# A change to a kernel

A Trainium2 kernel in raw Bass. Each change is traced through the code before it is run; then its result is given, and at the end why.

## The inputs

From the reference program:

~~~python
D_MODEL = 2048
BATCH = 1
SEQ = 256
DEPTH = 2
CTX_LEN = 256
GRID_W = 64
Q_BLOCK = 128
ROPE_THETA = 10000.0
EPS = 1e-6
GQA_HEADS = 8
GQA_KV_HEADS = 2
GQA_GROUP = GQA_HEADS // GQA_KV_HEADS
GQA_HEAD_DIM = 128
GQA_WIDTH = GQA_HEADS * GQA_HEAD_DIM
MLA_HEADS = 8
MLA_NOPE_DIM = 128
MLA_ROPE_DIM = 64
MLA_QK_DIM = MLA_NOPE_DIM + MLA_ROPE_DIM
MLA_V_DIM = 128
MLA_Q_RANK = 512
MLA_KV_RANK = 512
MLA_WIDTH = MLA_HEADS * MLA_V_DIM
D_MIX = GQA_WIDTH + MLA_WIDTH
IN_SIZES = (GQA_WIDTH, GQA_KV_HEADS * GQA_HEAD_DIM, GQA_KV_HEADS * GQA_HEAD_DIM, GQA_WIDTH,
            MLA_Q_RANK, MLA_KV_RANK, MLA_ROPE_DIM, MLA_WIDTH)
D_IN = GQA_WIDTH + 2 * GQA_KV_HEADS * GQA_HEAD_DIM + GQA_WIDTH + MLA_Q_RANK + MLA_KV_RANK + MLA_ROPE_DIM + MLA_WIDTH
D_POOL = D_MODEL // 2
D_ATTN = D_MODEL // 2
D_MIX_2 = D_POOL + D_ATTN
POOL_WINDOWS = (2, 4, 8, 16)
N_POOL_GROUPS = len(POOL_WINDOWS)
POOL_GROUP = D_POOL // N_POOL_GROUPS
DIFF_HEAD_DIM = 64
ROPE_BASE = 10000.0
def setup_inputs(seed=0):
    out = dict(first_inputs(seed))
    for name, value in second_inputs(seed + 1).items():
        if name != "x":
            out[name + "_2"] = value
    return out
def setup_inputs(seed=0):
    import zlib
    import numpy as np
    out = dict(_drawn_inputs(seed))
    spreads = {}
    factors = {'ctx': 3.554,
     'b_ada': 8.0,
     'norm_g': 8.0,
     'q_gain': 8.0,
     'k_gain': 8.0,
     'cq_gain': 8.0,
     'ckv_gain': 8.0,
     'w_uq': 3.374,
     'norm_w_2': 3.827,
     'pool_scale_2': 5.988,
     'q_norm_w_2': 8.0,
     'k_norm_w_2': 8.0,
     'lambda_q1_2': 3.451,
     'lambda_k1_2': 8.0,
     'lambda_k2_2': 7.483,
     'subln_w_2': 35.187}
    for name, (base, spread) in spreads.items():
        noise = np.random.default_rng([zlib.crc32(name.encode()), seed]).standard_normal(out[name].shape)
        drawn = base * np.exp(spread * noise) if base else spread * noise
        out[name] = __import__('jax').numpy.asarray(drawn.astype(out[name].dtype))
    for name, factor in factors.items():
        out[name] = (out[name] * factor).astype(out[name].dtype)
    return out
~~~

## The kernel

This version passes the check below. Parts that the changes do not touch are left out, as marked.

~~~python
# ... lines 1 to 4 stand in the diff
P = 128
D = 2048
KC = D // P
S = 256
T = 2 * S
HEADS = 8
HD = 128
KV_HEADS = 2
# ... lines 13 to 15 left out
LAYERS = 4
# ... lines 17 to 19 left out
PAD = 8
# ... lines 21 to 24 left out
GF = 256
ADA_UNIT = 2048
ADA_ROWS = 3 * D // P
ADA_BLOCKS = 3 * D // 512
ADA_FIRST = 8
ADA_QUADS = LAYERS * ADA_BLOCKS
ADA_RING = 6
OPEN_UNITS = 4 * (ADA_FIRST + 1)
ADA_SPANS = ((0, 2),) + tuple((layer, part) for layer in range(1, LAYERS) for part in range(3))
# ... lines 34 to 39 left out
BY_QUARTER = tuple((j, s) for s in range(4) for j in range(2))
PAIRED = ((0, 0), (1, 0), (0, 1), (1, 1), (0, 2), (0, 3), (1, 2), (1, 3))
IN_TURN = tuple((j, s) for j in range(2) for s in range(4))
LAT = slice(S, T)
# ... lines 44 to 49 stand in the diff
                        "knorm", "att", "qk", "sub", "perm", "step", "xsq"), 0)
    def add(kind, **kw):
# ... lines 52 to 60 stand in the diff
        at["ada"] += ada
        at["sq"] += sum(1 for h in range(2 * pairs) if squares(name, h))
        if evac in ("copy", "res"):
            at["fd"] += 2 * pairs
        else:
            at["fa"] += 2 * pairs
            at["tfull"] += 2 * pairs
        if evac == "res":
            at["xsq"] += 2 * pairs - 1
        if sub:
            at["sub"] += HEADS
    def attention(layer, comps, scale, slots, both, wide=False):
# ... lines 73 to 82 left out
    def all_stages(groups):
        return {4 * g + s: (kind, j, s) for g, (kind, j) in groups.items() for s in range(4)}
# ... lines 85 to 88 left out
    at["ada"] += ADA_FIRST
    for layer in range(LAYERS):
        both = layer % 2 == 0
        toks = ALL if both else LAT
        if layer > 0:
            add("root", layer=layer)
# ... lines 95 to 113 stand in the diff
                at["root"] += 1
                at["apply"] += RC
            count_ranks()
            for name, groups, t, turn in (("cq", [("QN", g, "feat") for g in range(4)]
                                           + [("QR", g, "feat") for g in range(2)], toks, ()),
                                          ("ckv", [("KN", g, "feat") for g in range(4)]
                                           + [("VM", g, "tok") for g in range(4)], ALL,
                                           (("KR", 0), ("QR", 0), ("QR", 1), ("QR", 2), ("QR", 3)))):
                add("short", name=name, layer=layer, toks=t, evac=groups, turn=turn,
                    ranks="ckv" if name == "cq" else None)
                at["slot"] += len(groups)
                at["group"] += len(groups)
                at["fd"] += len(groups)
                at["perm"] += len(turn)
                if name == "cq":
# ... lines 129 to 150 stand in the diff
    phases[-1]["end"] = dict(at)
    return phases
def squares(name, group):
    return name in ("q", "k") or (name == "kv" and group == 0)
def build(nc, dram, out):
    PH = plan_phases()
    SLOTS = PH[-1]["end"]["slot"]
    ctx = ExitStack()
    with ctx:
        cursor = [(nc.sbuf_base + 31) // 32 * 32]
        def place(name, shape, dt=F32, at=None):
# ... lines 162 to 184 left out
        Q = place("mix_a", [P, HEADS, T])
        G = place("mix_b", [P, HEADS, T])
# ... lines 187 to 190 left out
        ada_w = place("ada_w", [P, 2, ADA_UNIT])
# ... lines 192 to 205 left out
        pool_v = place("pool_values", [P, 2, PAD + S + PAD])
# ... lines 207 to 220 left out
        B = ctx.enter_context(nc.psum_tensor("turned", [P, 512], F32))
        AD = ctx.enter_context(nc.psum_tensor("modulation", [P, 512], F32))
        def sem(name):
            return ctx.enter_context(nc.semaphore(name))
        raw_landed = [sem(f"raw_landed{i}") for i in range(RAW)]
        ada_landed = [sem(f"ada_landed{i}") for i in range(ADA_RING)]
        high_done, low_done = sem("high_done"), sem("low_done")
        slot_used = sem("slot_used")
# ... lines 229 to 231 left out
        ada_used, ada_rowed = sem("ada_used"), sem("ada_rowed")
        ada_col, ada_ready = sem("ada_col"), sem("ada_ready")
# ... lines 234 to 245 left out
        tr_done, pt_done, o_done, o_read = sem("tr_done"), sem("pt_done"), sem("o_done"), sem("o_read")
        sub_sq, sub_sum, sub_root, sub_normed = sem("sub_sq"), sem("sub_sum"), sem("sub_root"), sem("sub_normed")
        y_high, y_low = sem("y_high"), sem("y_low")
# ... lines 249 to 252 left out
        ends = {e: sem(f"phase_end_{e}") for e in ("pe", "act", "dve")}
        own_act, own_dve, own_pool = sem("own_act"), sem("own_dve"), sem("own_pool")
        block = ctx.enter_context(nc.Block())
# ... lines 256 to 263 stand in the diff
            if pi > 0 and (ph["kind"] in HANDED or ph.get("sync")):
                for s in ends.values():
                    eng.wait_ge(s, pi)
        def rounds(ph, body):
            for i in range(ph["pairs"]):
                body(i)
        def columns_ready(layer, parts):
            return ADA_FIRST if layer == 0 and parts == 2 else \
                ADA_FIRST + ADA_SPANS.index((layer, parts - 1)) + 1
        def span_of(quad):
            return (quad - ADA_FIRST) // 4, (quad - ADA_FIRST) % 4
        FREE = []
        na = nd = 2
        for ph in PH:
# ... lines 278 to 288 left out
        for ph in PH:
# ... lines 290 to 299 left out
        for ph in PH:
# ... lines 301 to 306 left out
        for e, layer in enumerate(sorted(v[0] for v in SWAPS.values())):
            SWAP_DMAS.append(SWAP_DMAS[-1] + (2 if layer < 2 else 8))
        PARTS, n_parts = [], 0
        for ph in PH:
# ... lines 311 to 328 left out
        swapped = pool_s[:, :, 0:S]
        def opens(ph, i):
# ... lines 331 to 343 stand in the diff
                split(PH[pi + 1]["at"]["slot"] + beside[t])
        def slot_plan(ph, i):
            if opens(ph, i):
                return BY_QUARTER
            return PAIRED if ph["ahead"] and i == 0 else IN_TURN
# ... lines 349 to 363 left out
        def _(sp):
            ws, was = dram["w_slots"], dram["ada_slots"]
            def slot(n):
                if n >= RAW:
                    sp.wait_ge(slot_used, n - RAW + 1)
                sp.dma_start(raw[:, n % RAW, :], ws[n, :, :]).then_inc(raw_landed[n % RAW], 16)
                if n in SWAPS:
                    swap(*SWAPS[n])
            def swap(layer, kind, j, e):
                sp.wait_ge(freed_dve, GROUP_FREED[e])
                if kind == "k":
                    sp.wait_ge(k_normed, KNORMS[e] + 1)
                if e > 0:
                    sp.wait_ge(roped, e)
                buf = {"q": (Q, G), "k": (kb, k2)}[kind][layer // 2]
                half = 64 if layer < 2 else 16
                for p in range(0, P, half):
                    sp.dma_start(swapped[p:p + half, :, :], buf[p ^ half:(p ^ half) + half, 2 * j:2 * j + 2, LAT]
# ... lines 382 to 395 stand in the diff
                            sp.dma_start(consts.ap(), dram["consts"]).then_inc(const_in, 16)
                            sp.dma_start(xT[:, :, :], dram["x0"]).then_inc(x_in, 16)
                            for c in range(4):
                                for half in range(2):
                                    for u in range(8 * c + 4 * half, 8 * c + 4 * half + 4):
                                        unit(u)
# ... lines 402 to 406 left out
                            for u in range(4 * ADA_FIRST, OPEN_UNITS):
                                unit(u)
# ... lines 409 to 420 stand in the diff
                        slot(at["slot"] + k)
        @block.gpsimd
        def _(pool):
# ... lines 424 to 430 left out
            for ph in PH:
# ... lines 432 to 435 left out
                for n_tile, t in enumerate((6, 7, 4, 5, 2, 3, 0, 1)):
# ... lines 437 to 439 left out
                    pool.wait_ge(freed_dve, 2 + ph["at"]["fd"] + n_tile // 2 + 1)
                    own()
                    step(nc.gpsimd.tensor_copy(pool_v[:, seg, PAD:PAD + S], v))
                    src, dst, width = pool_v, pool_s, 1
                    while width < w:
# ... lines 445 to 448 left out
                        src, dst, width = dst, src, 2 * width
# ... lines 450 to 456 left out
                    nc.gpsimd.tensor_tensor(v, dst[:, seg, 0:S], v, ALU.subtract).then_inc(pooled, 1)
                    pool.wait_ge(pooled, 8 * (ph["layer"] - 2) + n_tile + 1)
# ... lines 459 to 461 left out
        def _(act):
            own_n = [0]
            def high(n):
# ... lines 465 to 467 left out
                if n >= SPL:
                    act.wait_ge(slot_used, n - SPL + 1)
                nc.scalar.copy(whi[:, n % SPL, :], raw[:, n % RAW, :]).then_inc(high_done, 1)
            def row_copy(b, units):
                if b > 0:
                    act.wait_ge(ada_col, b)
                act.wait_ge(ada_used, units)
                nc.scalar.copy(ada_row, (quad_bank(b) if b < ADA_FIRST else AD)[:, :]).then_inc(ada_rowed, 1)
# ... lines 476 to 478 left out
            def take_squares(complete, half, n, count):
                act.wait_ge(slot_used, complete)
                if count > 0:
                    act.wait_ge(sums_done, count)
                    if KNORMS[count]:
                        act.wait_ge(k_normed, KNORMS[count])
                nc.scalar.activation(tmp[:, 0:2, 0:n], M[:, 2 * half:2 * half + 2, 0:n],
                                     ACT.Square).then_inc(squared, 1)
            def rank_side(ph, k):
# ... lines 488 to 490 left out
                toks, raw_c, high_c, _, sq, root, mean, sums = rank_places(ph)
                w = toks.stop - toks.start
                if k == 0:
                    act.wait_ge(t_free, 1 + at["tfull"])
                    act.wait_ge(ada_col, ADA_FIRST + span_of(at["ada"])[0])
# ... lines 496 to 502 left out
                if k == 3:
                    for t in range(RC):
                        act.wait_ge(scaled, at["apply"] + t + 1)
                        nc.scalar.copy(high_c[:, t, :], raw_c[:, t, :]).then_inc(part_high, 1)
# ... lines 507 to 589 left out
            def sub_side(ph, k):
# ... lines 591 to 594 left out
                if k % 2:
                    act.wait_ge(sub_sum, ph["at"]["sub"] + t + 1)
                    mean_and_root(tmp[:, 3, 0:w], tmp[:, 2, 0:w], SC[:, 0, 0:w], 1.0 / HD).then_inc(sub_root, 1)
                    return
                if t == 0:
                    act.wait_ge(o_read, ph["at"]["att"])
                if ph["at"]["sub"] + t > 0:
                    act.wait_ge(sub_normed, ph["at"]["sub"] + t)
                nc.scalar.activation(tmp[:, 2, 0:w], G[:, t, toks], ACT.Square).then_inc(sub_sq, 1)
# ... lines 604 to 609 left out
            for pi, ph in enumerate(PH):
                at, kind = ph["at"], ph["kind"]
                handed_over(pi, act)
                if kind == "start":
# ... lines 614 to 617 left out
                    for c in range(2):
                        nc.scalar.copy(stat[:, 7, c:c + 1], sc32[:, c, 0:1]).then_inc(freed_act, 1)
                elif kind == "root":
                    x_root(ph["layer"])
                elif kind == "apply" and ph["name"] == "ada":
                    layer = ph["layer"]
                    act.wait_ge(ada_ready, columns_ready(layer, 2))
# ... lines 625 to 627 left out
                    if layer == 2:
                        act.wait_ge(x_final, KC)
                        act.dma_start(dram["x_scratch"], xT[:, :, LAT]).then_inc(x_out, 16)
                elif kind == "linear":
                    n0, par0 = at["slot"], at["group"] % 2
                    n = ph["toks"].stop - ph["toks"].start
                    def evac(i, j):
# ... lines 635 to 638 left out
                        if ph["evac"] == "res" and ph["layer"] == 1:
# ... lines 640 to 642 left out
                            for t in range(2):
# ... lines 644 to 647 left out
                                    act.wait_ge(x_tile, 2 * ph["layer"] + t + 1)
# ... lines 649 to 651 left out
                                dst = gained[:, t, :] if g == 0 else tmp[:, 4, t * S:(t + 1) * S]
# ... lines 653 to 656 left out
                            act.wait_ge(x_tile, 2 * ph["layer"] + 1)
# ... lines 658 to 661 left out
                        act.wait_ge(slot_used, n0 + 8 * i + 4 * (j + 1))
# ... lines 663 to 665 left out
                    def round_(i):
# ... lines 667 to 669 left out
                        for k in range(8):
                            if 8 * i + k >= ph["ahead"]:
                                high(n0 + 8 * i + k + 1)
                            if k == evac_slot(ph, i):
                                evac(i, 0)
                            head_side(ph, 8 * i + k)
# ... lines 676 to 685 stand in the diff
                    for k in range(len(ph["evac"]) if kind == "short" else 2):
                        high(at["slot"] + k + 1)
                        att_side(ph, at["slot"] + k)
                        rank_side(ph, k)
                elif kind == "attn":
                    a = ph["att"]
# ... lines 692 to 697 left out
                elif kind == "ysplit":
# ... lines 699 to 706 left out
                    for t in range(2 * HEADS):
                        src = (Q if t < HEADS else G)[:, t % HEADS, ph["toks"]]
                        nc.scalar.copy(hh[:, t, ph["toks"]], src).then_inc(y_high, 1)
# ... lines 710 to 719 left out
            act.wait_ge(x_out, 16 * LAYERS)
        @block.vector
        def _(dve):
# ... lines 723 to 734 left out
            def ada_columns(b):
                dve.wait_ge(ada_col, b + 1)
                src = quad_bank(b)[:, 0:16].rearrange("p (m c) -> p m c", m=4)
                dst = adaT[:, :, :].rearrange("p (b m) c -> p b m c", m=4)
# ... lines 739 to 742 left out
                last.then_inc(ada_ready, 1)
            def span_columns(span):
                dve.wait_ge(ada_col, ADA_FIRST + span + 1)
                layer, part = ADA_SPANS[span]
                r = layer * ADA_ROWS + part * KC
                src = AD[:, 0:64].rearrange("p (m b c) -> p b m c", m=4, b=4)
                dst = adaT[:, r:r + KC, :].rearrange("p (b m) c -> p b m c", m=4)
                bias = adaB[:, r:r + KC].rearrange("p (b m) -> p b m", m=4)
                for c in range(4):
                    last = nc.vector.tensor_tensor(dst[:, :, :, c], src[:, :, :, c], bias, ALU.add)
                last.then_inc(ada_ready, 1)
# ... lines 754 to 764 left out
            def rank_side(ph, k):
# ... lines 766 to 768 left out
                toks, raw_c, high_c, low_c, _, root, mean, _ = rank_places(ph)
# ... lines 770 to 923 left out
            def att_weights(a, s, ring, t0):
# ... lines 925 to 934 left out
                else:
# ... lines 936 to 939 left out
                    nc.vector.scalar_tensor_tensor(p0, tmp[:, t0 + (c0 + 1) % ring, 0:nk], r1, p0,
                                                   ALU.mult, ALU.add).then_inc(p_done, 1)
            def att_output(a, s, o):
                h, q0, _ = a["steps"][s]
                dve.wait_ge(o_done, a["at0"] + s + 1)
                if a["wide"]:
                    g = G[:, h, q0:q0 + P]
                    nc.vector.tensor_tensor(g, o, g, ALU.mult).then_inc(o_read, 1)
                else:
                    dst = (Q if a["comps"] == 1 else G)[:, h, q0:q0 + P]
                    nc.vector.tensor_copy(dst, o).then_inc(o_read, 1)
# ... lines 951 to 962 left out
            def sub_side(ph, k):
# ... lines 964 to 967 left out
                dve.wait_ge(sub_root, ph["at"]["sub"] + t + 1)
# ... lines 969 to 974 left out
            for pi, ph in enumerate(PH):
# ... lines 976 to 983 left out
                elif kind == "root":
                    layer = ph["layer"]
                    dve.wait_ge(ada_ready, columns_ready(layer, 2))
# ... lines 987 to 1009 left out
                elif kind == "linear":
                    n0, par0, toks = at["slot"], at["group"] % 2, ph["toks"]
                    n = toks.stop - toks.start
# ... lines 1013 to 1019 stand in the diff
                        half = (par0 + j) % 2
                        ps = M[:, 2 * half:2 * half + 2, :]
                        g = i * 2 + j
                        complete = n0 + 8 * i + group_end(ph, i, j)
                        if ph["evac"] == "copy":
                            if squares(ph["name"], g):
                                dve.wait_ge(squared, at["sq"] + g + 1)
                            else:
                                dve.wait_ge(slot_used, complete)
                            gain = None
                            if ph["mode"] == "tok" or (ph["mode"] == "kv" and j == 1):
                                v, gv = (v2, g) if ph["mode"] == "tok" else (vb, 0)
                                dst = v[:, :, :].rearrange("p t (g f) -> p t g f", f=GF)[:, :, gv, :]
                                ps = ps.rearrange("p b (h f) -> p (b h) f", f=GF)
                            else:
                                buf = {"Q": Q, "G": G, "KV": kb, "K2": k2, "C": craw}[ph["dst"]]
                                dst = buf[:, :, :].rearrange("p (g t) n -> p g t n", t=2)[:, 3 - g if ph["name"] == "pool_v" else g + ph["off"], :, toks]
                                ps = ps[:, :, 0:n]
                                gain = {"q": ("q_gain", "q_norm"), "kv": ("k_gain",) * 2,
                                        "k": ("k_norm",) * 2}.get(ph["name"])
                            if gain:
                                c = COL[gain[layer // 2]] + layer % 2
                                gain = cols[:, c:c + 1]
                            nc.vector.tensor_scalar(dst, ps, gain if gain is not None else 1.0, None,
# ... lines 1044 to 1049 stand in the diff
                            for t in range(2):
                                for st in ((0, 1) if n == T else (1,)):
                                    c = 2 * (layer // 2) + st
# ... lines 1053 to 1063 left out
                            if layer < LAYERS - 1 and g < 2 * ph["pairs"] - 1:
# ... lines 1065 to 1071 left out
                                else:
                                    done.then_inc(x_squared, 1)
                                    dve.wait_ge(x_squared, 6 * layer + g)
                                    nc.vector.tensor_tensor(tmp[:, 2:4, :], tmp[:, 2:4, :], sq,
                                                            ALU.add).then_inc(x_summed, 1)
                            if layer == 1 and g < 2 * ph["pairs"] - 1:
                                dve.wait_ge(x_gained, 2 * g + 2)
                                if g > 0:
                                    if g > 1:
                                        dve.wait_ge(x_gain_sum, g - 1)
                                    nc.vector.tensor_tensor(gained, gained,
                                                            tmp[:, 4, :].rearrange("p (t n) -> p t n", t=2),
                                                            ALU.add).then_inc(x_gain_sum, 1)
                        else:
                            dve.wait_ge(freed_act, 2 + at["fa"] + g + 1)
                            if ph["sub"]:
                                dve.wait_ge(sub_normed, at["sub"] + 2 * g + 2)
                            dst = (Q if ph["dst"] == "Q" else G)[:, :, :].rearrange(
                                "p (g t) n -> p g t n", t=2)[:, g, :, toks]
                            tp = tmp[:, 0:2, 0:n]
                            if ph["evac"] == "silu":
                                nc.vector.tensor_scalar(dst, tp, 1.0, None, ALU.mult).then_inc(t_free, 1)
                            else:
                                nc.vector.tensor_tensor(dst, dst, tp, ALU.mult).then_inc(t_free, 1)
                    def round_(i):
# ... lines 1097 to 1099 left out
                        for k in range(8):
                            if 8 * i + k >= ph["ahead"]:
                                low(n0 + 8 * i + k + 1)
                            if k == evac_slot(ph, i):
                                evac(i, 0)
                            head_side(ph, 8 * i + k)
# ... lines 1106 to 1113 stand in the diff
                    toks, layer = ph["toks"], ph["layer"]
                    n = toks.stop - toks.start
                    for k, (name, g, mode) in enumerate(ph["evac"]):
                        low(at["slot"] + k + 1)
                        rank_side(ph, k)
                        if 1 <= k <= len(ph["turn"]):
                            turn, j = ph["turn"][k - 1]
# ... lines 1121 to 1124 left out
                            rotate(x, B[:, None, 0:S], tmp[:, 2:3, 0:S], ropeB, 1).then_inc(turned, 1)
                        half = (at["group"] + k) % 2
                        ps = M[:, 2 * half:2 * half + 2, :]
                        dve.wait_ge(slot_used, at["slot"] + k + 1)
                        if mode == "tok":
                            dst = vm[:, :, g * GF:(g + 1) * GF]
                            ps = ps.rearrange("p b (h f) -> p (b h) f", f=GF)
                        else:
                            buf = {"QN": qn, "QR": qr, "KN": kn}[name]
                            dst, ps = buf[:, 2 * g:2 * g + 2, toks], ps[:, :, 0:n]
                        nc.vector.tensor_copy(dst, ps).then_inc(freed_dve, 1)
                elif kind == "kr":
# ... lines 1137 to 1140 left out
                    dve.wait_ge(slot_used, at["slot"] + 2)
                    nc.vector.tensor_copy(krb[:, 0, :], M[:, 2 * half, :]).then_inc(freed_dve, 1)
                elif kind == "mix":
                    toks = ALL if ph["layer"] % 2 == 0 else LAT
                    n = toks.stop - toks.start
                    for k in range(2):
                        low(at["slot"] + k + 1)
                        for e in range(2):
# ... lines 1149 to 1152 left out
                            for t in range(2):
                                c = COL["pool_scale"] + 8 * (ph["layer"] - 2) + 2 * pg + t
                                last = nc.vector.tensor_scalar(Q[:, 2 * pg + t, toks], M[:, 2 * half + t, 0:n],
                                                               cols[:, c:c + 1], None, ALU.mult)
                            last.then_inc(freed_dve, 1)
# ... lines 1158 to 1164 stand in the diff
                            att_max(a, s + 1, 4)
                            att_weights(a, s, 4, 0)
                            att_weights(a, s + 1, 4, 0)
# ... lines 1168 to 1170 left out
                elif kind == "ysplit":
                    for t in range(2 * HEADS):
                        src = (Q if t < HEADS else G)[:, t % HEADS, ph["toks"]]
                        dve.wait_ge(y_high, 2 * HEADS * ph["layer"] + t + 1)
                        nc.vector.tensor_tensor(hl[:, t, ph["toks"]], src, hh[:, t, ph["toks"]].bitcast(F32),
                                                ALU.subtract).then_inc(y_low, 1)
# ... lines 1177 to 1180 left out
        def _(pe):
# ... lines 1182 to 1186 left out
            def rank_side(ph, k):
                if not ph.get("ranks") or k != 0:
                    return
                toks, _, _, _, sq, _, _, sums = rank_places(ph)
# ... lines 1191 to 1231 left out
            def ada_unit(u):
                q = u % 4
                place, landed, count = unit_place(u)
                pe.wait_ge(landed, 16 * count)
                if q == 0 and u >= 8:
                    pe.wait_ge(ada_ready, u // 4 - 1)
# ... lines 1238 to 1241 left out
                ins.then_inc(ada_used, 1)
# ... lines 1243 to 1250 left out
            def span_unit(u):
                span, part = span_of(u // 4)
                k = 4 * part + u % 4
                place, landed, count = unit_place(u)
                pe.wait_ge(landed, 16 * count)
                if k == 0:
                    pe.wait_ge(ada_ready, ADA_FIRST + span)
                for j in range(4):
                    ins = nc.tensor.matmul(AD[32 * j:32 * j + 32, :], sc32[:, k, :],
                                           place[:, j * 512:(j + 1) * 512], start=k == 0, stop=k == KC - 1)
                ins.then_inc(ada_used, 1)
            def span_cols(span):
                pe.wait_ge(ada_rowed, ADA_FIRST + span + 1)
                conds = IDENT.rearrange("p (j r) -> p j r", j=4)[:, :, 0:4]
                for m in range(4):
                    ins = nc.tensor.matmul(AD[:, 16 * m:16 * m + 16], ada_row[:, m * P:(m + 1) * P], conds,
                                           start=True, stop=True)
                ins.then_inc(ada_col, 1)
# ... lines 1269 to 1329 left out
            def att_values(a, s, pt, o):
                h, _, nk = a["steps"][s]
# ... lines 1332 to 1337 left out
            def att_side(ph, slot, pos):
# ... lines 1339 to 1342 left out
                if pos == 1 and s >= 1:
                    if s >= 2:
                        pe.wait_ge(o_read, a["at0"] + s - 1)
# ... lines 1346 to 1354 left out
            def sub_side(ph, k):
                if not ph["sub"] or k % 2:
                    return
                t, w = k // 2, ph["toks"].stop - ph["toks"].start
                pe.wait_ge(sub_sq, ph["at"]["sub"] + t + 1)
# ... lines 1360 to 1370 stand in the diff
                        j, s = BY_QUARTER[k]
                        if kk == 0:
# ... lines 1373 to 1379 left out
                        if kk == KS - 1:
                            ins.then_inc(slot_used, 1)
                    def opening():
                        for u in range(8):
                            ada_unit(u)
                            if u == 3:
                                pe.wait_ge(x_added, KC - 1)
# ... lines 1387 to 1406 left out
                        for u in range(4 * ADA_FIRST, OPEN_UNITS):
                            span_unit(u)
                    def round_(i):
# ... lines 1410 to 1416 stand in the diff
                                free_half(g0 + 2 * i + j)
                            n = n0 + 8 * i + k
                            pe.wait_ge(low_done, n + 1)
                            for kk in range(KS):
                                c = KS * s + kk
                                first, last = c == 0, c == KC - 1
                                if slot_plan(ph, i) is PAIRED and j == 0:
                                    if ph["name"] == "out":
                                        pe.wait_ge(y_low, KC * ph["layer"] + c + 1)
                                    else:
                                        pe.wait_ge(part_low, PARTS[pi - 1] + c + 1)
# ... lines 1428 to 1432 left out
                                if kk == KS - 1:
                                    ins.then_inc(slot_used, 1)
                                att_side(ph, n, kk)
# ... lines 1436 to 1450 stand in the diff
                        if layer == 1:
                            pe.wait_ge(x_gain_sum, g - 1)
# ... lines 1453 to 1456 left out
                        if layer == 1:
                            pe.wait_ge(x_gained, 2 * g + 2)
                            for t in range(2):
# ... lines 1460 to 1467 stand in the diff
                    rh, rl = rank_places(PH[pi - 1])[2:4]
                    for k, (_, _, mode) in enumerate(ph["evac"]):
                        n, half = at["slot"] + k, (at["group"] + k) % 2
                        free_half(at["group"] + k)
                        pe.wait_ge(low_done, n + 1)
                        for kk in range(KS):
                            if k == 0:
                                pe.wait_ge(part_low, PARTS[pi - 1] + kk + 1)
# ... lines 1476 to 1480 left out
                        ins.then_inc(slot_used, 1)
# ... lines 1482 to 1490 left out
                elif kind == "kr":
                    half = at["group"] % 2
                    free_half(at["group"])
                    for k in range(2):
                        n = at["slot"] + k
                        pe.wait_ge(low_done, n + 1)
                        for kk in range(8):
# ... lines 1498 to 1500 left out
                            if kk == 7:
                                ins.then_inc(slot_used, 1)
                            if kk % 2:
                                att_side(ph, n, kk // 2)
                elif kind == "mix":
                    toks = ALL if ph["layer"] % 2 == 0 else LAT
                    w = toks.stop - toks.start
                    for k in range(2):
# ... lines 1509 to 1512 left out
                        for e in range(2):
# ... lines 1514 to 1518 left out
                            for t in range(2):
                                for kk in range(2):
                                    ins = nc.tensor.matmul(M[:, 2 * half + t, 0:w], wr[:, e, kk, t * P:(t + 1) * P],
                                                           Q[:, 2 * pg + kk, toks], start=kk == 0, stop=kk == 1)
                            ins.then_inc(mix_done, 1)
                            if e == 1:
                                nc.tensor.drain().then_inc(slot_used, 1)
# ... lines 1526 to 1532 stand in the diff
                        t, v = s - 2, s - 3
                        if 0 <= t < len(a["steps"]):
                            if t >= 2:
                                pe.wait_ge(pt_done, a["at0"] + t - 1)
                            att_transpose(a, t, tmp[:, t % 4, :], SC[:, t % 2, :])
                        if v >= 0:
                            if v >= 2:
                                pe.wait_ge(o_read, a["at0"] + v - 1)
# ... lines 1541 to 1584 left out
    return dict(consts=consts, rope_gqa=rope(128, 64), rope_mla=rope(64, 32), rope_diff=rope(64, 16),
                pool_edge=np.ascontiguousarray(edge, f), select=sel)
# ... lines 1587 to 1595 left out
    for layer in range(2):
# ... lines 1597 to 1609 left out
    for layer in range(2):
# ... lines 1611 to 1625 left out
    ada = np.stack([i["w_ada"][0], i["w_ada"][1], i["w_ada_2"][0], i["w_ada_2"][1]])
# ... lines 1627 to 1629 left out
    ada = np.concatenate([first.reshape(-1, P, ADA_UNIT)] + spans)
# ... lines 1631 to 1658 left out
~~~

## The check

Each version is built for the chip and then run in the instruction-level simulator with its race detector on. The run must end, and the outputs must be finite and agree with the reference within bounds. A version can fail by a data race, a semaphore race, a deadlock, NaN or inf, wrong values, a read of memory that it has not written, or a refusal by the build. The simulator fills memory that was never written with NaN and refuses most reads of bytes that still belong to an earlier tile.

## Change 1, to the kernel above

~~~diff
--- before.py
+++ after.py
@@ -1,4 +1,5 @@
 from contextlib import ExitStack
+import itertools
 import numpy as np
 import concourse.bass as bass
 from concourse import mybir
@@ -44,6 +45,9 @@
 ALL = slice(0, T)
 def lam_init(layer):
     return 0.8 - 0.6 * float(np.exp(-0.3 * layer))
+ONE, SECOND = ((0, 1), (0, 5)), ((1, 1), (1, 5))
+FOUR = ((0, 1), (0, 3), (0, 5), (0, 7))
+ALONG = ONE + SECOND + ((2, 1), (2, 5), (3, 1))
 def plan_phases():
     phases = []
     at = dict.fromkeys(("slot", "group", "fd", "fa", "tfull", "ada", "sq", "ms", "root", "apply", "head", "kroot",
@@ -52,9 +56,13 @@
         ph = dict(kind=kind, at=dict(at), **kw)
         phases.append(ph)
         return ph
-    def linear(name, layer, pairs, toks, mode, evac, dst, ada=0, sync=False, heads=None, att=None, sub=None,
+    def linear(name, layer, pairs, toks, mode, evac, dst, twos=(), front=0, sync=False, heads=None, att=None, sub=None,
                ahead=0, off=0, ranks=None):
-        add("linear", name=name, layer=layer, pairs=pairs, toks=toks, mode=mode, evac=evac, dst=dst, ada=ada,
+        ada, u = (front + 2 * len(twos)) // 4, 4 * at["ada"]
+        units = {(i, k): (u + front + 2 * n, u + front + 2 * n + 1) for n, (i, k) in enumerate(twos)}
+        assert (front + 2 * len(twos)) % 4 == 0
+        add("linear", name=name, layer=layer, pairs=pairs, toks=toks, mode=mode, evac=evac, dst=dst,
+            units=units, front=tuple(range(u, u + front)),
             sync=sync, heads=heads or {}, att=att, sub=sub, ahead=ahead, off=off, ranks=ranks)
         at["slot"] += 8 * pairs
         at["group"] += 2 * pairs
@@ -95,19 +103,20 @@
             add("apply", layer=layer, name="ada")
             at["apply"] += KC
         q_heads = {7: ("q", 0, 0), 8: ("q", 1, 0), 9: ("q", 0, 1), 11: ("q", 1, 1), 12: ("q", 2, 0), 14: ("q", 2, 1)}
+        q_units = dict(twos=((0, 1), (0, 5)) + SECOND) if layer == 0 else dict(front=6, twos=ONE[:1])
         if layer < 2:
-            linear("q", layer, 2, toks, "feat", "copy", "Q", heads=q_heads, ahead=5, ada=2)
-            linear("kv", layer, 1, ALL, "kv", "copy", "KV", ada=1, heads=all_stages({0: ("q", 3), 1: ("k", 0)}))
+            linear("q", layer, 2, toks, "feat", "copy", "Q", heads=q_heads, ahead=5, **q_units)
+            linear("kv", layer, 1, ALL, "kv", "copy", "KV", twos=(ONE, FOUR)[layer], heads=all_stages({0: ("q", 3), 1: ("k", 0)}))
             att = attention(layer, 1, HD ** -0.5, 34, both)
             att["first"] = at["slot"]
-            linear("cq", layer, 1, toks, "feat", "copy", "C", att=att, ada=1)
-            linear("ckv", layer, 1, ALL, "feat", "copy", "C", att=att, off=2, ada=1)
-            linear("g_mla", layer, 2, toks, "feat", "silu", "G", att=att, ada=2)
+            linear("cq", layer, 1, toks, "feat", "copy", "C", att=att, twos=(FOUR, ())[layer])
+            linear("ckv", layer, 1, ALL, "feat", "copy", "C", att=att, off=2, twos=FOUR)
+            linear("g_mla", layer, 2, toks, "feat", "silu", "G", att=att, twos=(FOUR + SECOND, ONE + SECOND)[layer])
             add("kr", layer=layer, att=att)
             at["slot"] += 2
             at["group"] += 1
             at["fd"] += 1
-            linear("g_gqa", layer, 2, toks, "feat", "gate", "Q", sync=True, ranks="cq", ada=1)
+            linear("g_gqa", layer, 2, toks, "feat", "gate", "Q", sync=True, ranks="cq", twos=(ONE + SECOND, ())[layer])
             def count_ranks():
                 at["step"] += RC
                 at["ms"] += RC
@@ -129,22 +138,23 @@
                     count_ranks()
             add("attn", layer=layer, att=attention(layer, 1, (HD + 64) ** -0.5, 0, both, True), name="mla")
         else:
-            ada = 2 if layer == 2 else 0
-            linear("q", layer, 2, toks, "feat", "copy", "G", heads=q_heads, ahead=5, ada=ada)
-            linear("k", layer, 2, ALL, "feat", "copy", "K2", ada=ada,
+            both_rounds = ONE + SECOND if layer == 2 else ()
+            linear("q", layer, 2, toks, "feat", "copy", "G", heads=q_heads, ahead=5, **q_units)
+            linear("k", layer, 2, ALL, "feat", "copy", "K2", twos=both_rounds,
                    heads=all_stages({0: ("q", 3), 1: ("k", 0), 2: ("k", 1), 3: ("k", 2)}))
-            linear("v", layer, 2, ALL, "tok", "copy", "V2", ada=ada, heads=all_stages({0: ("k", 3)}))
+            linear("v", layer, 2, ALL, "tok", "copy", "V2", twos=both_rounds, heads=all_stages({0: ("k", 3)}))
             att = attention(layer, 2, 64 ** -0.5, 34, both)
             att["first"] = at["slot"]
-            linear("pool_v", layer, 2, toks, "feat", "copy", "Q", ada=ada, att=att)
+            linear("pool_v", layer, 2, toks, "feat", "copy", "Q", twos=both_rounds, att=att)
             add("mix", layer=layer, att=att)
             at["slot"] += 2
             at["group"] += 4
             at["fd"] += 4
-            linear("pool_g", layer, 2, toks, "feat", "gate", "Q", ada=ada, att=att)
-            linear("attn_g", layer, 2, toks, "feat", "gate", "G", ada=ada, sync=True, sub=True)
+            linear("pool_g", layer, 2, toks, "feat", "gate", "Q", att=att)
+            linear("attn_g", layer, 2, toks, "feat", "gate", "G", sync=True, sub=True)
         add("ysplit", layer=layer, toks=toks)
-        linear("out", layer, 4, toks, "feat", "res", "X", ada=4 if layer < LAYERS - 1 else 0, ahead=3)
+        linear("out", layer, 4, toks, "feat", "res", "X", front=2,
+               twos=ALONG if layer in (0, 2) else ONE[:1], ahead=3)
         if layer != 1:
             add("store", layer=layer)
     assert at["ada"] == ADA_QUADS, at["ada"]
@@ -256,8 +266,6 @@
         N_CONST = 16 * 4
         N_TABLES = 16 * 4
         X_IN = {0: 32, 1: 64, 2: 96, 3: 112}
-        ADA_AFTER = (1, 1, 5, 5)
-        ADA_COLUMN = 6
         HANDED = ("start", "attn", "ysplit")
         def handed_over(pi, eng):
             ph = PH[pi]
@@ -331,13 +339,30 @@
             return ph["at"]["slot"] == 0 and i == 0
         def quad_bank(b):
             return (AD, B)[b % 2]
+        UNIT_AT, last_in = [], {}
+        turn = itertools.count()
+        AWAY = {u: r for ph in PH if ph["kind"] == "linear" and len(ph["front"]) == 6
+                for r, u in enumerate(ph["front"][2:])}
+        times = [0] * ADA_RING
+        for u in range(4 * ADA_QUADS):
+            r = u % ADA_RING if u < OPEN_UNITS else AWAY[u] if u in AWAY else 4 + next(turn) % 2
+            times[r] += 1
+            UNIT_AT.append((r, times[r], last_in.get(r)))
+            last_in[r] = u
         def unit_place(u):
-            if u < OPEN_UNITS:
-                r = u % ADA_RING
-                place = ada_w[:, r - 4, :] if r >= 4 else \
-                    (Q, G)[r // 2][:, 4 * (r % 2):4 * (r % 2) + 4, :].rearrange("p t n -> p (t n)")
-                return place, ada_landed[r], u // ADA_RING + 1
-            return ada_w[:, u % 2, :], ada_landed[4 + u % 2], OPEN_UNITS // ADA_RING + (u - OPEN_UNITS) // 2 + 1
+            r, count, _ = UNIT_AT[u]
+            place = ada_w[:, r - 4, :] if r >= 4 else \
+                (Q, G)[r // 2][:, 4 * (r % 2):4 * (r % 2) + 4, :].rearrange("p t n -> p (t n)")
+            return place, ada_landed[r], count
+        AHEAD = {(2, 3): 2, (2, 7): 3, (3, 2): 4, (3, 4): 5, (3, 6): 0, (3, 7): 1}
+        def front_of(layer):
+            return next(ph["front"] for ph in PH if ph["kind"] == "linear" and ph["name"] == "q" and
+                        ph["layer"] == layer)
+        def ends_span(u):
+            return u >= OPEN_UNITS and u % 4 == 3 and span_of(u // 4)[1] == 3
+        def columns_at(ph, i, k):
+            us = ph["units"].get((i, k), ())
+            return [span_of(u // 4)[0] for u in us if ends_span(u)]
         def split_beside(pi, t, split):
             beside = {5: {3: 1, 5: 2, 7: 3, 10: 4, 13: 5}, 3: {3: 1, 7: 2, 11: 3}}[PH[pi + 1]["ahead"]]
             if t in beside:
@@ -382,14 +407,16 @@
                                  ).then_inc(perm_done, 16)
             def unit(u):
                 place, landed, _ = unit_place(u)
-                used = u + 1 - (ADA_RING if u < OPEN_UNITS else 2)
-                if used > 0:
-                    sp.wait_ge(ada_used, used)
+                if UNIT_AT[u][2] is not None:
+                    sp.wait_ge(ada_used, UNIT_AT[u][2] + 1)
+                if u in AWAY:
+                    layer = next(ph["layer"] for ph in PH if ph["kind"] == "linear" and u in ph["front"])
+                    sp.wait_ge(y_low, KC * layer)
                 sp.dma_start(place, was[u, :, :]).then_inc(landed, 16)
             for ph in PH:
                 at = ph["at"]
                 if ph["kind"] == "linear":
-                    n0, u0 = at["slot"], 4 * at["ada"]
+                    n0 = at["slot"]
                     def round_(i):
                         if opens(ph, i):
                             sp.dma_start(sc_in[:, :, :], dram["cond"]).then_inc(cond_in, 16)
@@ -409,12 +436,15 @@
                             return
                         for k in range(8):
                             slot(n0 + 8 * i + k)
-                            if ph["name"] == "out" and ph["layer"] < 2 and i == 0 and k == 0:
-                                sp.wait_ge(slot_used, n0)
-                            if i < ph["ada"] and k in ADA_AFTER:
-                                for q in range(4):
-                                    if ADA_AFTER[q] == k:
-                                        unit(u0 + 4 * i + q)
+                            if ph["name"] == "out" and (i, k) == (0, 0):
+                                if ph["layer"] < 2:
+                                    sp.wait_ge(slot_used, n0)
+                                for u in ph["front"]:
+                                    unit(u)
+                            for u in ph["units"].get((i, k), ()):
+                                unit(u)
+                            if ph["name"] == "out" and ph["layer"] < LAYERS - 1 and (i, k) in AHEAD:
+                                unit(front_of(ph["layer"] + 1)[AHEAD[(i, k)]])
                     rounds(ph, round_)
                 elif ph["kind"] in ("short", "kr", "mix"):
                     for k in range(len(ph["evac"]) if ph["kind"] == "short" else 2):
@@ -676,10 +706,8 @@
                             att_side(ph, n0 + 8 * i + k)
                             sub_side(ph, 8 * i + k)
                             rank_side(ph, 8 * i + k)
-                            if k == ADA_COLUMN and i < ph["ada"]:
-                                span, part = span_of(at["ada"] + i)
-                                if part == 3:
-                                    row_copy(ADA_FIRST + span, 4 * (at["ada"] + i) + 4)
+                            for span in columns_at(ph, i, k - 1):
+                                row_copy(ADA_FIRST + span, 4 * (ADA_FIRST + 4 * span) + 16)
                         evac(i, 1)
                     rounds(ph, round_)
                 elif kind in ("short", "kr", "mix"):
@@ -1013,7 +1041,6 @@
                     layer = ph["layer"]
                     if ph["evac"] == "res":
                         dve.wait_ge(x_in, X_IN[layer])
-                        dve.wait_ge(ada_ready, columns_ready(layer, 3))
                     if ph["name"] in ("kv", "k") and layer > 0:
                         dve.wait_ge(x_out, 16 * layer)
                     def evac(i, j):
@@ -1044,6 +1071,8 @@
                                                     ALU.mult).then_inc(freed_dve, 1)
                         elif ph["evac"] == "res":
                             dve.wait_ge(slot_used, complete)
+                            if g == 0:
+                                dve.wait_ge(ada_ready, columns_ready(layer, 3))
                             xg = xT[:, :, :].rearrange("p (g t) n -> p g t n", t=2)
                             gate = adaT[:, :, :].rearrange("p (g t) c -> p g t c", t=2)
                             base = (layer * ADA_ROWS + 2 * KC) // 2
@@ -1106,8 +1135,8 @@
                             att_side(ph, n0 + 8 * i + k)
                             sub_side(ph, 8 * i + k)
                             rank_side(ph, 8 * i + k)
-                        if i < ph["ada"] and span_of(at["ada"] + i)[1] == 3:
-                            span_columns(span_of(at["ada"] + i)[0])
+                            for span in columns_at(ph, i, k - 2):
+                                span_columns(span)
                         evac(i, 1)
                     rounds(ph, round_)
                 elif kind == "short":
@@ -1158,7 +1187,7 @@
                         att_side(ph, at["slot"] + k)
                 elif kind == "attn":
                     a = ph["att"]
-                    outs = (B, AD)
+                    outs = (AD, B)
                     for s in range(0, len(a["steps"]) + 4, 2):
                         if s < len(a["steps"]):
                             att_max(a, s, 4)
@@ -1360,11 +1389,16 @@
                 nc.tensor.matmul(SC[:, 0, 0:w], ONES, tmp[:, 2, 0:w], start=True, stop=True).then_inc(sub_sum, 1)
             for pi, ph in enumerate(PH):
                 at, kind = ph["at"], ph["kind"]
+                if kind == "ysplit":
+                    if ph["layer"] < 2:
+                        pe.wait_ge(o_read, at["att"] - 1)
+                    for u in PH[pi + 1]["front"]:
+                        span_unit(u)
                 handed_over(pi, pe)
                 if kind == "start":
                     pe.wait_ge(cond_ready, 1)
                 elif kind == "linear":
-                    n0, g0, u0, toks = at["slot"], at["group"], 4 * at["ada"], ph["toks"]
+                    n0, g0, toks = at["slot"], at["group"], ph["toks"]
                     w = toks.stop - toks.start
                     def opening_part(h):
                         k, kk = h // KS, h % KS
@@ -1410,7 +1444,6 @@
                         if opens(ph, i):
                             opening()
                             return
-                        beside = i < ph["ada"]
                         for k, (j, s) in enumerate(slot_plan(ph, i)):
                             half = (g0 + j) % 2
                             if s == 0:
@@ -1436,15 +1469,15 @@
                             head_side(ph, 8 * i + k)
                             sub_side(ph, 8 * i + k)
                             rank_side(ph, 8 * i + k)
-                            if beside and k in ADA_AFTER:
-                                for q in range(4):
-                                    if ADA_AFTER[q] == k:
-                                        span_unit(u0 + 4 * i + q)
-                            if beside and k == ADA_COLUMN and span_of(at["ada"] + i)[1] == 3:
-                                span_cols(span_of(at["ada"] + i)[0])
+                            for u in ph["units"].get((i, k), ()):
+                                span_unit(u)
+                            for span in columns_at(ph, i, k - 1):
+                                span_cols(span)
                     rounds(ph, round_)
                     if ph["evac"] == "res" and ph["layer"] < LAYERS - 1:
                         layer, g = ph["layer"], 2 * ph["pairs"] - 1
+                        for u in front_of(layer + 1)[0:2]:
+                            span_unit(u)
                         pe.wait_ge(x_summed, at["xsq"] + g)
                         token_sums(tmp[:, 2, :], 0, True)
                         token_sums(tmp[:, 3, :], 0, False)
@@ -1460,8 +1493,12 @@
                                 token_sums(tmp[:, 4, t * S:(t + 1) * S], 4, False)
                         pe.wait_ge(freed_dve, 2 + at["fd"] + g + 1)
                         token_sums(tmp[:, 1, :], 0, False).then_inc(x_sums, 1)
+                        for u in front_of(layer + 1)[2:4]:
+                            span_unit(u)
                 elif kind == "root":
                     x_broadcast(ph["layer"])
+                    for u in front_of(ph["layer"])[4:6]:
+                        span_unit(u)
                 elif kind == "short":
                     toks = ph["toks"]
                     w = toks.stop - toks.start
@@ -1526,7 +1563,7 @@
                             att_side(ph, n, (1, 3)[e])
                 elif kind == "attn":
                     a = ph["att"]
-                    outs = (B, AD)
+                    outs = (AD, B)
                     for s in range(len(a["steps"]) + 3):
                         if s % 2 == 0 and s < len(a["steps"]):
                             att_score_pair(a, s, 4)
~~~

### Trace

1. Hunks in order.
- Import of `itertools`.
- `ONE`, `SECOND`, `FOUR`, `ALONG`: (round, slot) positions, each for two ada units.
- `linear` takes `twos` and `front` in place of `ada`, and stores `units` and `front`.
- New schedules for layers 0-1, then 2-3.
- `ADA_AFTER` and `ADA_COLUMN` are removed.
- `UNIT_AT`, `AWAY`, `unit_place`, `AHEAD`, `front_of`, `ends_span`, `columns_at`: ring slots of `ada_w`, Q and G, counts on `ada_landed`, places of the column work.
- SP: `unit` waits on `ada_used` and, for away units, on `y_low`; new issue points.
- ACT: `row_copy` at slot k-1. DVE: the `columns_ready(layer, 3)` wait moves to g == 0; `span_columns` at k-2. PE: `span_unit` and `span_cols` at the new places, also before the `ysplit` handover, after the last round of `out`, and in `root`.
- The attention `outs` pair becomes (AD, B) on DVE and PE.

2. Does the plan add up to `ADA_QUADS` = 4*12 = 48? It begins with 8 (`at["ada"] += ADA_FIRST`).
Layer 0 in units: q 8, kv 4, cq 8, ckv 8, g_mla 12, g_gqa 8, out 2+14 = 16. That is 64, or 16 quads.
Layer 1: q 6+2 = 8, kv 8, cq 0, ckv 8, g_mla 8, g_gqa 0, out 2+2 = 4. That is 36, or 9 quads.
Layer 2: q 8, k 8, v 8, pool_v 8, out 16, or 12 quads. Layer 3: q 8, out 4, or 3 quads.
8+16+9+12+3 = 48, so `assert at["ada"] == ADA_QUADS` holds, and every per-phase count divides by 4.

3. Unit numbers follow from `u = 4 * at["ada"]`.
Layer 0: q 32-39, kv 40-43, cq 44-51, ckv 52-59, g_mla 60-71, g_gqa 72-79, out 80-95.
Layer 1: q 96-103, kv 104-111, ckv 112-119, g_mla 120-127, out 128-131.
Layer 2: q 132-139, k 140-147, v 148-155, pool_v 156-163, out 164-179.
Layer 3: q 180-187, out 188-191.
The opening covers 32-35, which match q's (0,1) and (0,5).

4. Ring check, first trips. Units 0-35 use r = u % 6. Unit 36 gets r = 4 with last user 34, so SP waits `ada_used` >= 35, the old u-1. Unit 37 gets r = 5 and last user 35.
Units 98-101 are `front[2:]` of layer 1's q and take r = 0..3 in Q and G; the last users were opening units. SP also waits `y_low` >= 16. DVE raises `y_low` only after waiting `y_high`, so both readers of Q and G in `ysplit` of layer 0 are past. PE consumes 98-101 before q's slots, and q's evacuation into Q waits for those slots. Whether another name aliases Q or G stands in left-out placement lines.

5. Is `ada_used` raised in unit order? PE runs front 80-81 before `ysplit`, 82-95 in `out`, 96-97 after the rounds, 98-99 after `x_sums`, 100-101 in `root`, and 102-103 at q (0,1). The order is ascending. SP issues 98-101 before 96-97, but those are on different ring semaphores, so `landed` counts per ring slot stay right.

6. Does the early front collide in bank AD? Units 80-81 are written before `handed_over`. With `outs = (AD, B)`, the even step 14 of a sixteen-step attention reads AD and the final odd step reads B. `pe.wait_ge(o_read, at["att"] - 1)` leaves only the last read open, provided the step count is even; the step list is in left-out lines. Unit 80 also waits `ada_ready` >= 8+3 by `if k == 0`. The swap of `outs` fits this wait.

7. Where do spans end? A span has 16 units; span s ends at 32+16s+15: 47, 63, 79, 95, 111, 127, 143, 159, 175, 191.
47: cq pairs 44,45 at (0,1) and 46,47 at (0,3). PE calls `span_cols(0)` at k = 4, ACT `row_copy(8, 48)` at k = 4, DVE `span_columns(0)` at k = 5. `4 * (ADA_FIRST + 4 * span) + 16` = 48 matches unit 47.
63: g_mla (0,3), columns at 4 and 5. 79: g_gqa (1,5), columns at 6 and 7. 95: out, front 80,81, then (0,1) 82, (0,5) 84, (1,1) 86, (1,5) 88, (2,1) 90, (2,5) 92, (3,1) 94,95; columns at (3,2) and (3,3).

8. Span 4 ends at 111. Layer 1's kv has `twos=(ONE, FOUR)[layer]`, so FOUR: (0,1) 104,105; (0,3) 106,107; (0,5) 108,109; (0,7) 110,111.
`ends_span(111)`: 111 >= 36, 111 % 4 = 3, `span_of(27)` = ((27-8)//4, 19 % 4) = (4, 3). True, so `columns_at(ph, 0, 7)` = [4].
Who asks for k = 7? PE and ACT call `columns_at(ph, i, k - 1)` with k in 0..7, so at most 6. DVE calls `columns_at(ph, i, k - 2)`, at most 5. kv has one round (pairs = 1), and the key holds i = 0, so no later round picks it up. On PE the printed loop is followed directly by `rounds(ph, round_)`; on ACT and DVE by `evac(i, 1)`. So `row_copy(12, 112)`, `span_cols(4)` and `span_columns(4)` are never emitted.

9. Consequence. `ada_ready` gets 8 from `ada_columns` and one each from spans 0-3: 12 at most. The next unit, 112, belongs to span 5, part 0, q = 0, so its k == 0. PE reaches it at layer 1's ckv (0,1) and executes `pe.wait_ge(ada_ready, ADA_FIRST + span)` = 13.
Could DVE still raise it? The next `span_columns` is span 5, after unit 127, and waits `ada_col` >= 14; PE must first pass unit 112. Nothing else printed increments `ada_ready`. PE waits for ever; ACT, DVE and SP then stall on `slot_used`.

10. The other ends: 127 at g_mla (1,5), 143 at k (0,5), 159 at pool_v (0,5), 175 at out (2,1), 191 at out (0,1). All have k <= 5 and get columns. Only 111 falls off the loop.

11. The moved DVE wait: `columns_ready(layer, 3)` is now at g == 0, ahead of the gate read and after `slot_used`. For layer 0 it needs 9, raised in cq. It closes.

12. Weighing. The lost column step for span 4 is certain on every schedule and stops PE in layer 1's ckv. Earlier candidates (Q and G reuse, the AD front) close on `y_low` and `o_read` as far as printed. The forecast is a hang with PE waiting for `ada_ready` to reach 13.

Verdict before the run: it deadlocks (chance of passing: 3 in 100).

### Result

The version deadlocked.

~~~text
DeadlockException: Deadlock detected!
simulate(): machine quiescent with 52 timeline(s) still parked — deadlock:
  core 0 I-16066: parked on SemWait { wait: SyncWait { sync_type: semaphore, id: 120, ant_name: Some("ada_ready"), wait_mode: sem_ge_imm, wait_value: Some(13), wait_reg: None }, receive_overhead_ns: 29 }
  core 0 I-1700: parked on SemWait { wait: SyncWait { sync_type: semaphore, id: 114, ant_name: Some("freed_dve"), wait_mode: sem_ge_imm, wait_value: Some(81), wait_reg: None }, receive_overhead_ns: 8 }
  core 0 I-3227: parked on SemWait { wait: SyncWait { sync_type: semaphore, id: 150, ant_name: Some("max_done"), wait_mode: sem_ge_imm, wait_value: Some(75), wait_reg: None }, receive_overhead_ns: 4 }
[cut]
~~~

## Trying a fix

Step 8 found it: unit 111 ends span 4 at kv's (0, 7), which no `columns_at` call reaches, so `ada_ready` stays at 12 below the parked 13. The printed schedule has no other such end. The repair ends the span by (0, 5), in layer 1's `cq`.

~~~diff
--- before.py
+++ after.py
@@ -107,8 +107,8 @@
         if layer < 2:
             linear("q", layer, 2, toks, "feat", "copy", "Q", heads=q_heads, ahead=5, **q_units)
-            linear("kv", layer, 1, ALL, "kv", "copy", "KV", twos=(ONE, FOUR)[layer], heads=all_stages({0: ("q", 3), 1: ("k", 0)}))
+            linear("kv", layer, 1, ALL, "kv", "copy", "KV", twos=ONE, heads=all_stages({0: ("q", 3), 1: ("k", 0)}))
             att = attention(layer, 1, HD ** -0.5, 34, both)
             att["first"] = at["slot"]
-            linear("cq", layer, 1, toks, "feat", "copy", "C", att=att, twos=(FOUR, ())[layer])
+            linear("cq", layer, 1, toks, "feat", "copy", "C", att=att, twos=(FOUR, ONE)[layer])
             linear("ckv", layer, 1, ALL, "feat", "copy", "C", att=att, off=2, twos=FOUR)
             linear("g_mla", layer, 2, toks, "feat", "silu", "G", att=att, twos=(FOUR + SECOND, ONE + SECOND)[layer])
~~~

Layer 1's kv takes 104-107 and cq 108-111, so the total stays 48 quads and later unit numbers stay put. Unit 111 at (0, 5) gets its row copy and PE columns at slot 6 and DVE columns at slot 7, which lifts `ada_ready` to 13 before ckv's unit 112. These positions match the old schedule. The remaining risk is a later fault hidden by this one, in the away units in Q and G or the early AD front, whose placement and step lists are left out. Chance of passing: 78 in 100.

The patched version passed the check.

The pass confirms that ending span 4 at slot 5 of layer 1's `cq` cures the fault; the patched version was not run on a chip. No wait is added. The patch gives up part of the new schedule: `cq` in layer 1 carries four units again and `kv` four instead of eight. `FOUR` still holds (0, 7), so an assert that every span end has k at most 5 would guard it. The two lines belong together: either one alone would change the total and break `assert at["ada"] == ADA_QUADS`.

## Why change 1 failed

The deciding rule, from the code: work looked up with `k - d` in the slot loop is emitted only if the entry's slot plus d is at most 7. PE and ACT use d = 1 and DVE uses 2, so a span must end by slot 5.

Before the change, the last units stood at slot 5, the columns at `ADA_COLUMN` = 6, and DVE's `span_columns` after the loop.

The Trainium skill's page on debugging hangs lists an unsatisfiable semaphore wait as a cause, so a chip would hang too (not run).

The trace in hindsight. Step 8 decided it, and step 9 gave the exact wait value that the message prints. Recounted, the quads of step 2, the span ends of step 7 and the limits on k in steps 8 and 10 hold.

The claim in step 9 that "ACT, DVE and SP then stall on `slot_used`" is not confirmed: the other waits shown are on `freed_dve` and `max_done`.

Steps 4 and 6 rested partly on left-out lines, namely the placements that might alias Q and G and the attention step list. The deadlock does not settle them. The patched version keeps both the away units and the swapped `outs`, and its pass supports them in the simulator only.

To carry over. When per-slot work is moved to a table and its follow-up is looked up at a fixed offset such as `k - 1` or `k - 2`, check that every entry's slot plus the offset still falls inside the loop on each engine. Then compare the increments actually emitted with the next wait's value.
